# A change to a kernel

A Trainium2 kernel in Tile for eight cores. Each change is traced through the code before it is run; then its result is given, and at the end why.

## The inputs

From the reference program:

~~~python
D_MODEL = 1024
BATCH = 1
SEQ = 1024
DEPTH = 1
GRID_W = 64
D_CONV = 512
CONV_WIDTH = 31
N_HEADS = 8
HEAD_DIM = 64
D_ATTN = N_HEADS * HEAD_DIM
WIN_H_MAX = 8
WIN_W = 16
N_EXPERTS = 64
TOP_K = 8
N_GROUPS = 8
TOPK_GROUPS = 4
D_EXPERT = 256
D_SHARED = 256
ROUTE_SCALE = 2.5
DISPATCH_BLOCK = 128
EPS = 1e-6
SPLITS = (D_CONV, 2 * D_CONV, 2 * D_CONV + D_ATTN, 2 * D_CONV + 2 * D_ATTN,
          2 * D_CONV + 3 * D_ATTN, 2 * D_CONV + 3 * D_ATTN + D_MODEL)
D_IN = 2 * D_CONV + 3 * D_ATTN + 2 * D_MODEL
kernel_name = 'hybrid_conformer_natten_moe_block'
_drawn_inputs = setup_float32
def setup_float32(seed: int = 0) -> dict:
    key = jax.random.key(0)
    ks = jax.random.split(key, 24)
    L = DEPTH
    f32 = jnp.float32
    def nrm(k, shape, scale):
        return jax.random.normal(k, shape, f32) * scale
    return {
        'x': nrm(ks[0], (BATCH, SEQ, D_MODEL), 1.0),
        'norm_mix_g': 1.0 + nrm(ks[1], (L, D_MODEL), 0.02),
        'w_in': nrm(ks[2], (L, D_MODEL, D_IN), D_MODEL ** -0.5),
        'q_norm_g': 1.0 + nrm(ks[3], (L, HEAD_DIM), 0.02),
        'k_norm_g': 1.0 + nrm(ks[4], (L, HEAD_DIM), 0.02),
        'rpb': nrm(ks[5], (L, N_HEADS, 2 * WIN_H_MAX - 1, 2 * WIN_W - 1), 0.5),
        'conv_dw_w': nrm(ks[6], (L, CONV_WIDTH, 1, D_CONV), CONV_WIDTH ** -0.5),
        'conv_dw_b': nrm(ks[7], (L, D_CONV), 0.02),
        'conv_ln_g': 1.0 + nrm(ks[8], (L, D_CONV), 0.02),
        'conv_ln_b': nrm(ks[9], (L, D_CONV), 0.02),
        'w_conv_out': nrm(ks[10], (L, D_CONV, D_MODEL), D_CONV ** -0.5),
        'w_attn_out': nrm(ks[11], (L, D_ATTN, D_MODEL), D_ATTN ** -0.5),
        'w_o': nrm(ks[12], (L, D_MODEL, D_MODEL), D_MODEL ** -0.5),
        'norm_ffn_g': 1.0 + nrm(ks[13], (L, D_MODEL), 0.02),
        'w_router': nrm(ks[14], (L, D_MODEL, N_EXPERTS), D_MODEL ** -0.5),
        'router_bias': nrm(ks[15], (L, N_EXPERTS), 0.01),
        'w_exp_gate': nrm(ks[16], (L, N_EXPERTS, D_MODEL, D_EXPERT), D_MODEL ** -0.5),
        'w_exp_up': nrm(ks[17], (L, N_EXPERTS, D_MODEL, D_EXPERT), D_MODEL ** -0.5),
        'w_exp_down': nrm(ks[18], (L, N_EXPERTS, D_EXPERT, D_MODEL), D_EXPERT ** -0.5),
        'w_sh_gate': nrm(ks[19], (L, D_MODEL, D_SHARED), D_MODEL ** -0.5),
        'w_sh_up': nrm(ks[20], (L, D_MODEL, D_SHARED), D_MODEL ** -0.5),
        'w_sh_down': nrm(ks[21], (L, D_SHARED, D_MODEL), D_SHARED ** -0.5),
    }
def setup_float32(seed=0):
    import zlib
    import numpy as np
    out = dict(_drawn_inputs(seed))
    spreads = {}
    factors = {'q_norm_g': 2.783, 'k_norm_g': 2.877}
    for name, (base, spread) in spreads.items():
        noise = np.random.default_rng([zlib.crc32(name.encode()), seed]).standard_normal(out[name].shape)
        drawn = base * np.exp(spread * noise) if base else spread * noise
        out[name] = __import__('jax').numpy.asarray(drawn.astype(out[name].dtype))
    for name, factor in factors.items():
        out[name] = (out[name] * factor).astype(out[name].dtype)
    return out
def setup_inputs():
    return {k: jnp.asarray(v).astype(jnp.bfloat16) for k, v in setup_float32(0).items()}
~~~

## The kernel

This version passes the check below. Parts that the changes do not touch are left out, as marked.

~~~python
import numpy as np
import ml_dtypes
from concourse import bass, mybir
from concourse.replica_groups import get_cc_xor_peer_info
BF = mybir.dt.bfloat16
F16 = mybir.dt.float16
F32 = mybir.dt.float32
ALU = mybir.AluOpType
ACTF = mybir.ActivationFunctionType
AX = mybir.AxisListType
EPS = 1e-6
BIG = 1e30
C8 = ("core_a", "core_b", "hbm")
GROUP = [list(range(8))]
CAP = 32
FULL = CAP
LAST = 4
def input_shard_spec():
    return {
        "x": (None, C8, None),
        "rpb": (None, C8, None, None),
        "conv_dw_w": (None, None, None, C8),
        "conv_dw_b": (None, C8),
    }
def kernel(tc, ins, outs):
# ... lines 26 to 28 left out
    mm = nc.tensor.matmul
    V, A, G = nc.vector, nc.scalar, nc.gpsimd
    def after(inst, earlier):
        tc.add_manual_dep(inst.ins, earlier.ins.name,
                          mybir.DependencyInfo(mybir.DependencyClass.Sync, mybir.DependencyReason.DATA), reason="order")
    flow = []
    DEPTH = 3
    def bulk(out, in_):
        i = ld(out=out, in_=in_)
        if len(flow) >= DEPTH:
            after(i, flow[-DEPTH])
        flow.append(i)
        return i
    def bulk_rows(dst, src, step=128):
        k = src.shape[0] // 128
        q = step // 128
        v = src.rearrange("(k p) f -> p k f", p=128)
        for i in range(0, k, q):
            bulk(dst[:, i:i + q], v[:, i:i + q])
    def hold(trigger):
        flow.extend([trigger] * DEPTH)
    def exchange(dst, src, stream, behind=None, **pat):
        with tc.collective(replica_groups=GROUP, shared_outs=[dst], sems=1, stream=stream) as cc:
            inc = cc.remote_dma_broadcast_einops(dst, src, remote_sem=cc.sems[0], **pat)
            trigger = cc.last_trigger
            if behind is not None:
                tc.add_manual_dep(trigger.ins, behind.ins.name,
                                  mybir.DependencyInfo(mybir.DependencyClass.NoSync, mybir.DependencyReason.DATA), reason="order")
            cc.wait_inc(cc.sems[0], inc, acquire=[dst])
            return trigger
    def gather(moves, own):
        sems = [(tc.alloc_semaphore(f"arrived{q}", fresh=True), tc.alloc_semaphore(f"sent{q}", fresh=True)) for q, _, _, _ in moves]
        def engines(peer):
            return bin(peer.peer_dma_mask).count("1")
        def peer_of(logical, rank, arm):
            return get_cc_xor_peer_info(logical, rank, node_id_4=arm.node_id_4)
# ... lines 65 to 68 left out
        with tc.tile_critical(name=f"gather{moves[0][0]}", done=done):
            for arm in nc.gpsimd.switch_core_id(n=128):
                rank = arm.logical % 8
                for (q, dst, src, tile), (arrived, sent) in zip(moves, sems):
                    if rank:
# ... lines 74 to 76 left out
                        if engines(peer) < 16:
                            nc.gpsimd.sem_inc(sent, 16 - engines(peer))
                    else:
                        total = sum(engines(peer_of(arm.logical + r, r, arm)) for r in range(1, 8))
                        nc.gpsimd.sem_inc(sent, 16)
                        nc.gpsimd.sem_inc(arrived, 112 - total)
    with tc.sbuf_pool(name="persist", bufs=1) as pp:
# ... lines 84 to 86 left out
        def b1(shape, dt, name, slot=None):
            if slot is None:
                slot = order[turn[0] % len(order)]
                turn[0] += 1
            return ps.tile(shape, dt, name=name, tag=f"s{slot}", bufs=1)
        def b2(shape, dt, name):
            return ps.tile(shape, dt, name=name, tag="b2", bufs=2)
        lnd = pp.tile([128, 1], F32, name="lnd")
        xo = pp.tile([128, 1024], BF, name="xo")
        ld(out=xo[:], in_=ins["x"][0])
        gm1 = pp.tile([1, 1024], BF, name="gm1")
        expo = pp.tile([128, 8], F32, name="expo")
# ... lines 99 to 101 left out
        def const(arr, dt, name):
            t = pp.tile(list(arr.shape), dt, name=name)
            src = nc.inline_tensor(arr, name=name + "_c")
            lda(out=t[:], in_=src[:, :])
            return t
        shift = np.zeros((128, 36), np.float32)
        for r in range(124):
            if 0 <= r % 31 + 4 - r // 31 < 36:
                shift[r, r % 31 + 4 - r // 31] = 1.0
        c16 = const(np.concatenate([np.eye(128), np.tile(np.eye(32), (4, 1)), np.triu(np.ones((128, 128)), 1), shift,
                                    np.tile(np.arange(1, CAP + 1), (128, 1)), 2 * np.eye(128)], 1).astype(f16np), F16, "c16")
        id16, i32, tri, sh16, iot = c16[:, 0:128], c16[:, 128:160], c16[:, 160:288], c16[:, 288:324], c16[:, 324:324 + CAP]
        twoI = c16[:, 324 + CAP:452 + CAP]
        lda(out=gm1[:], in_=ins["norm_mix_g"][0:1, :])
        rpd = nc.dram_tensor("rpd", [17, 160], BF)
# ... lines 117 to 120 left out
        ones = pp.tile([128, 128], F16, name="ones")
        G.memset(ones[:], 1.0)
        wca = pp.tile([128, 8, 1024], BF, name="wca")
        wcv, wat = wca[:, 0:4], wca[:, 4:8]
        wo = pp.tile([128, 8, 1024], BF, name="wo")
        wsg = pp.tile([128, 8, 512], BF, name="wsg")
        wsd = pp.tile([128, 2, 1024], BF, name="wsd")
        wrt = pp.tile([128, 8, 64], BF, name="wrt")
        NPRE = 5
        weg = [pp.tile([128, 8, 512], BF, name=f"weg{e}") for e in range(NPRE)]
        wed = [pp.tile([128, 2, 1024], BF, name=f"wed{e}") for e in range(NPRE)]
        lnr = pp.tile([128, 2, 512], F16, name="lnr")
        gfb = pp.tile([128, 1024], BF, name="gfb")
        rbb = pp.tile([128, 64], BF, name="rbb")
        ctr = pp.tile([128, 8, 64], F16, name="ctr")
        atr = pp.tile([128, 8, 64], F16, name="atr")
        gr = pp.tile([128, 8, 256], F16, name="gr")
        z = pp.tile([128, 512], F16, name="z")
        zt = pp.tile([128, 512], F16, name="zt")
        zs = pp.tile([128, 512], F16, name="zs")
        cat = pp.tile([128, 8, 128], F16, name="cat")
        lnst = pp.tile([128, 16], F32, name="lnst")
        gh = pp.tile([128, 8], F32, name="gh")
        whl = lnr[:].rearrange("p i (k e) -> p i k e", e=64)
        with tc.manual_schedule(engines={mybir.EngineType.PE, mybir.EngineType.DVE, mybir.EngineType.Activation}):
            with tc.sbuf_pool(name="p1", bufs=1) as p1:
                wi = p1.tile([128, 8, 576], BF, name="wi")
                win = ins["w_in"][0].rearrange("(k p) f -> p k f", p=128)
                def wcols(parts):
                    return [ld(out=wi[:, :, off:off + width], in_=win[:, :, bass.ds(pid * width + base, width)])
                            for off, base, width in parts]
                wcols(((0, 1024, 64), (64, 1536, 64), (128, 2048, 64)))
                dwz = p1.tile([124, 2, 4, 32], BF, name="dwz")
# ... lines 154 to 157 left out
                cs = np.clip(cols - 8, 0, 48)
                inside = (cols[None, :] >= cs[:, None]) & (cols[None, :] < cs[:, None] + 16)
                msk = np.where(np.concatenate([inside, inside], 0), 0.0, BIG).astype(bf16np)
                flip = np.zeros((128, 128), np.float32)
                for i in range(64):
                    flip[63 - i, i] = flip[127 - i, 64 + i] = -1.0
                braw = p1.tile([128, 14, 64], BF, name="braw")
                junk = p1.tile([128, 512], F16, name="junk")
                junkv = p1.tile([128, 512], BF, name="junkv")
                ss = p1.tile([128, 2], F32, name="ss")
                A.activation(junk[:], xo[:, 0:512], ACTF.Square, scale=1.0 / 32, accum_out=ss[:, 0:1])
                V.tensor_tensor_reduce(out=junkv[:], in0=xo[:, 512:1024], in1=xo[:, 512:1024], scale=1.0 / 1024, scalar=0.0,
                                       op0=ALU.mult, op1=ALU.add, accum_out=ss[:, 1:2])
                rs = p1.tile([128, 1], F32, name="rs")
                V.tensor_scalar(rs[:], ss[:, 0:1], ss[:, 1:2], EPS, op0=ALU.add, op1=ALU.add)
                G.tensor_tensor(out=rs[:], in0=rs[:], in1=expo[:, 0:1], op=ALU.pow)
                gmb = b2([128, 2, 512], F32, "gmb")
                for i in range(2):
                    mm(gmb[:, i], lhsT=ones[0:1, :], rhs=gm1[:, i * 512:(i + 1) * 512], start=True, stop=True)
                hts, htos, hxs = [], [], []
                for i in range(2):
                    hx = p1.tile([128, 512], F16, name=f"hx{i}")
                    V.scalar_tensor_tensor(out=hx[:], in0=xo[:, i * 512:(i + 1) * 512], scalar=rs[:], in1=gmb[:, i],
                                           op0=ALU.mult, op1=ALU.mult)
                    hps = b1([128, 4, 128], F16, "hps", i)
                    for k in range(4):
                        nc.tensor.transpose(hps[:, k, :], hx[:, k * 128:(k + 1) * 128], id16)
                    hto = p1.tile([128, 512], F16, name=f"hto{i}")
                    A.copy(hto[:], hps[:].rearrange("p k t -> p (k t)"))
                    htos.append(hto)
                    hts.append(p1.tile([128, 8, 4, 128], F16, name=f"ht{i}"))
# ... lines 189 to 199 left out
                def hcol(k, lo, hi):
                    return hts[k // 4][:, lo:hi, k % 4, :]
                flow.append(trig)
                flow.extend([trig] * (DEPTH - 1))
# ... lines 204 to 210 left out
                qg = p1.tile([64, 2], BF, name="qg")
                ld(out=qg[:, 0:1], in_=ins["q_norm_g"][0].unsqueeze(1))
                ld(out=qg[:, 1:2], in_=ins["k_norm_g"][0].unsqueeze(1))
                dwb0 = p1.tile([128, 2], BF, name="dwb0")
                for i in range(4):
                    ld(out=dwb0[i * 32:(i + 1) * 32, :], in_=ins["conv_dw_b"][0].rearrange("(g c) -> c g", g=2))
                qgf = p1.tile([64, 1], F32, name="qgf")
                dwb = p1.tile([128, 2], F32, name="dwb")
                def warm(n, ptile):
                    for _ in range(n):
                        mm(ptile[:, 0:512], lhsT=id16, rhs=xo[:, 0:512], start=True, stop=True)
                warm(13, b2([128, 512], F32, "warm"))
                for c in ((320, 2560, 128), (448, 3584, 128)):
                    for i in wcols((c,)):
# ... lines 225 to 228 left out
                lnb = p1.tile([128, 2, 512], BF, name="lnb")
                bulk(lnb[:, 0], ins["conv_ln_g"][0:1, :].to_broadcast([128, 512]))
                bulk(lnb[:, 1], ins["conv_ln_b"][0:1, :].to_broadcast([128, 512]))
                bulk_rows(wo, ins["w_o"][0])
                bulk(gfb[:], ins["norm_ffn_g"][0:1, :].to_broadcast([128, 1024]))
                bulk(rbb[:], ins["router_bias"][0:1, :].to_broadcast([128, 64]))
                bulk(wrt[:], ins["w_router"][0].rearrange("(k p) f -> p k f", p=128))
                bulk_rows(wsg[:, :, 0:256], ins["w_sh_gate"][0], 512)
                bulk_rows(wsg[:, :, 256:512], ins["w_sh_up"][0], 512)
                def expert_loads(g, d, first):
                    loads = []
                    for dst, name in ((g[:, :, 0:256], "w_exp_gate"), (g[:, :, 256:512], "w_exp_up")):
                        src = ins[name][0].rearrange("e (k p) f -> p e k f", p=128)
                        for k in (0, 4):
                            loads.append((dst[:, k:k + 4], src[:, bass.ds(first, 1), k:k + 4].rearrange("p e k f -> p (e k) f")))
                    src = ins["w_exp_down"][0].rearrange("e (k p) f -> p e k f", p=128)
                    for k in range(2):
                        loads.append((d[:, k:k + 1], src[:, bass.ds(first, 1), k:k + 1].rearrange("p e k f -> p (e k) f")))
                    return loads
                def load_expert(e):
                    for dst, src in expert_loads(weg[e], wed[e], pid * 8 + e):
                        bulk(dst, src)
                qkf = p1.tile([128, 8, 128], F32, name="qkf")
                qn = p1.tile([128, 8, 128], F16, name="qn")
                vt = p1.tile([128, 8, 64], F16, name="vt")
                qT = p1.tile([64, 1024], F16, name="qT")
                kT = p1.tile([64, 1024], F16, name="kT")
                qss = p1.tile([128, 16], F32, name="qss")
                qrs = p1.tile([128, 16], F32, name="qrs")
                wtab = p1.tile([128, 2, 36], F16, name="wtab")
                diag = p1.tile([128, 72, 32], F16, name="diag")
                vps = b1([128, 8, 64], F32, "vps", 2)
                qk = [b1([128, 8, 64], F32, "qk0", 3), b1([128, 8, 64], F32, "qk1", 0)]
                wps = b1([128, 72], F32, "wps", 1)
                def proj_qk(i, ks):
                    for t in range(i * 4, i * 4 + 4):
                        for k in ks:
                            mm(qk[i][:, t % 4 * 2:t % 4 * 2 + 2, :].rearrange("p a b -> p (a b)"), lhsT=hcol(k, t, t + 1), rhs=wi[:, k, 0:128],
                               start=(k == 0 and t % 4 == 0), stop=(k == 7 and t % 4 == 3), skip_group_check=True)
                def proj_v(ks):
                    for t in range(8):
                        for k in ks:
                            mm(vps[:, t, :], lhsT=hcol(k, t, t + 1), rhs=wi[:, k, 128:192],
                               start=(k == 0 and t == 0), stop=(k == 7 and t == 7), skip_group_check=True)
                def make_diag(g):
                    V.tensor_tensor(out=diag[:, g * 36:g * 36 + 36], in0=i32.unsqueeze(1).to_broadcast([128, 36, 32]),
                                    in1=wtab[:, g].unsqueeze(2).to_broadcast([128, 36, 32]), op=ALU.mult)
                for kh in range(2):
# ... lines 277 to 280 left out
                    if kh == 0:
                        for g in range(2):
                            mm(wps[:, g * 36:g * 36 + 36], lhsT=dwz[:, g].rearrange("p a b -> p (a b)"), rhs=sh16[0:124, :], start=g == 0,
                               stop=g == 1, skip_group_check=True)
                        V.tensor_scalar(wtab[:].rearrange("p g j -> p (g j)"), wps[:], 0.5, None, op0=ALU.mult)
                        make_diag(0)
                u = p1.tile([128, 2, 264], F16, name="u")
                V.memset(u[:, :, 0:4], 0.0)
                V.memset(u[:, :, 260:264], 0.0)
                uu = p1.tile([64, 1024], F16, name="uu")
                bt = p1.tile([128, 14, 64], BF, name="bt")
                bi = p1.tile([128, 9, 64], BF, name="bi")
                def square_qk(i):
                    A.activation(qkf[:, i * 4:i * 4 + 4, :].rearrange("p a b -> p (a b)"), qk[i][:].rearrange("p a b -> p (a b)"),
                                 ACTF.Square, scale=0.125)
                def rms_qk(i):
                    s8 = slice(i * 8, i * 8 + 8)
                    V.tensor_reduce(out=qss[:, s8], in_=qkf[:, i * 4:i * 4 + 4, :].rearrange("p a (b d) -> p (a b) d", d=64),
                                    axis=AX.X, op=ALU.add)
                    V.tensor_scalar(qss[:, s8], qss[:, s8], EPS, None, op0=ALU.add)
                    G.tensor_tensor(out=qrs[:, s8], in0=qss[:, s8], in1=expo[:, 0:8], op=ALU.pow)
                def norm_qk(i):
                    V.tensor_tensor(out=qn[:, i * 4:i * 4 + 4, :].rearrange("p a (b d) -> p (a b) d", d=64), in0=qk[i][:],
                                    in1=qrs[:, i * 8:i * 8 + 8].unsqueeze(2).to_broadcast([128, 8, 64]), op=ALU.mult)
                def transpose_qk(i):
                    tps = b1([128, 4, 128], F16, "tps", 3)
                    for t in range(4):
                        nc.tensor.transpose(tps[:, t, :], qn[:, i * 4 + t, :], id16)
                    cl = slice(i * 512, i * 512 + 512)
                    A.activation(qT[:, cl], tps[0:64].rearrange("p a b -> p (a b)"), ACTF.Copy, scale=qgf[:])
                    V.tensor_copy(kT[:, cl], tps[64:128].rearrange("p a b -> p (a b)"))
                aps = {}
                def proj_conv(h, ks):
                    if h not in aps:
                        aps[h] = b1([128, 512], F32, f"aps{h}", 1 + h)
                    for k in ks:
                        mm(aps[h][:], lhsT=wi[:, k, 192:320], rhs=hcol(k, h * 4, h * 4 + 4), start=k == 0, stop=k == 7)
                ths = {}
                def gate_conv(h):
                    ths[h] = p1.tile([64, 512], F16, name="th", bufs=2)
                    A.activation(ths[h][:], aps[h][64:128], ACTF.Tanh, scale=0.5)
                def gated(h):
                    V.scalar_tensor_tensor(out=uu[:, h * 512:(h + 1) * 512], in0=ths[h][:], scalar=1.0, in1=aps[h][0:64],
                                           op0=ALU.add, op1=ALU.mult)
                def phases(g):
                    for p in range(4):
                        V.tensor_copy(u[p * 32:(p + 1) * 32, g, 4:260], uu[g * 32:g * 32 + 32, bass.ds(p, 256, step=4)])
                def conv(g):
                    for j in range(9):
                        mm(cps[:, g * 256:(g + 1) * 256], lhsT=diag[:, g * 36 + j * 4:g * 36 + j * 4 + 4, :].rearrange("p q c -> p (q c)"),
                           rhs=u[:, g, j:j + 256], start=(g == 0 and j == 0), stop=(g == 1 and j == 8), skip_group_check=True)
                square_qk(0)
                A.copy(vt[:], vps[:])
# ... lines 334 to 340 left out
                gate_conv(0)
                fps = b2([128, 2, 512], F32, "fps")
                for h in range(2):
                    mm(fps[:, h, 0:448].rearrange("p (a b) -> p a b", a=7), lhsT=flt, rhs=braw[:, h * 7:h * 7 + 7, :], start=True, stop=True)
                for h in range(2):
                    V.tensor_tensor(out=bt[:, h * 7:h * 7 + 7, :], in0=fps[:, h, 0:448].rearrange("p (a b) -> p a b", a=7),
# ... lines 347 to 352 left out
                oa = p1.tile([128, 8, 64], F16, name="oa")
                blk = {}
                def rows(b):
                    if b < 2:
                        return 0, 8, bt[:, 6 - 2 * b:14 - 2 * b, :]
                    if b < 6:
                        return 2 * b - 4, 9, bi[:]
                    return 8, 8, bt[:, 14 - 2 * b:22 - 2 * b, :]
                def att_scores(b):
                    r0, nr, bias = rows(b)
                    n = nr * 64
                    sps = b2([128, 1024], F32, "sps")
                    mm(sps[:, 0:512], lhsT=qT[:, b * 128:(b + 1) * 128], rhs=kT[:, r0 * 64:r0 * 64 + 512], start=True, stop=True)
                    if nr == 9:
                        mm(sps[:, 512:576], lhsT=qT[:, b * 128:(b + 1) * 128], rhs=kT[:, r0 * 64 + 512:r0 * 64 + 576], start=True, stop=True)
                    blk[b] = sps
                def att_exp(b):
                    r0, nr, bias = rows(b)
                    n, sps = nr * 64, blk[b]
                    sm = p1.tile([128, 576], F32, name="sm", bufs=2)
                    mn = p1.tile([128, 1], F32, name="mn", bufs=2)
                    V.tensor_tensor_reduce(out=sm[:, 0:n], in0=sps[:, 0:n], in1=bias.rearrange("p a b -> p (a b)"), scale=1.0, scalar=3e38,
                                           op0=ALU.add, op1=ALU.min, accum_out=mn[:])
                    pe = p1.tile([128, 576], F16, name="pe", bufs=3)
                    sume = p1.tile([128, 1], F32, name="sume", bufs=3)
                    A.activation(pe[:, 0:n], sm[:, 0:n], ACTF.Exp, scale=-1.0, bias=mn[:], accum_out=sume[:])
                    blk[b] = (pe, sume)
                def att_transpose(b):
                    r0, nr, _ = rows(b)
                    pe, sume = blk[b]
                    pps = b1([128, 5, 128], F16, "pps")
                    for i in range(4):
                        nc.tensor.transpose(pps[:, i, :], pe[:, i * 128:(i + 1) * 128], id16)
                    if nr == 9:
                        nc.tensor.transpose(pps[0:64, 4, :], pe[:, 512:576], id16)
                    pT = p1.tile([128, 5, 128], F16, name="pT", bufs=2)
                    V.tensor_copy(pT[:, 0:4, :], pps[:, 0:4, :])
                    if nr == 9:
                        V.tensor_copy(pT[0:64, 4, :], pps[0:64, 4, :])
                    rec = p1.tile([128, 1], F32, name="rec", bufs=2)
                    V.reciprocal(rec[:], sume[:])
                    blk[b] = (pT, rec)
                def att_out(b):
                    r0, nr, _ = rows(b)
                    pT, rec = blk[b]
                    ops = b1([128, 64], F32, "ops")
                    for i in range(4):
                        mm(ops[:], lhsT=pT[:, i, :], rhs=vt[:, r0 // 2 + i, :], start=i == 0, stop=(i == 3 and nr == 8))
                    if nr == 9:
                        mm(ops[:], lhsT=pT[0:64, 4, :], rhs=vt[0:64, r0 // 2 + 4, :], start=False, stop=True)
                    A.activation(oa[:, b, :], ops[:], ACTF.Copy, scale=rec[:])
                gt = p1.tile([128, 8, 2, 128], F16, name="gt")
                gates = [(m, h, k) for m in range(2) for h in range(2) for k in range(8)]
                gtile = {}
                def gate_steps(n):
                    for m, h, k in gates[:n]:
                        if k == 0:
                            gtile[0] = b1([128, 512], F32, "gps", 0)
                        gps = gtile[0]
                        mm(gps[:], lhsT=wi[:, k, 320 + m * 128:448 + m * 128], rhs=hcol(k, h * 4, h * 4 + 4),
                           start=k == 0, stop=k == 7)
                        if k == 7:
                            A.activation(gt[:, h * 4:(h + 1) * 4, m, :], gps[:].rearrange("p (a b) -> p a b", a=4), ACTF.Tanh, scale=0.5)
                    del gates[:n]
                cv = p1.tile([64, 1024], F16, name="cv")
                cvp = p1.tile([128, 2, 256], F16, name="cvp")
                def conv_phases(g):
                    for p in range(4):
                        (G if g == 0 else V).tensor_copy(cv[g * 32:(g + 1) * 32, bass.ds(3 - p, 256, step=4)], cvp[p * 32:(p + 1) * 32, g])
                proj_conv(1, range(5))
                att_scores(0)
                proj_conv(1, range(5, 8))
                gate_conv(1)
                att_exp(0)
                gated(0)
                att_scores(1)
                att_exp(1)
                gated(1)
                transpose_qk(1)
                V.tensor_copy(dwb[:], dwb0[:])
                gate_steps(8)
                cps = None
                c2 = ctr[:].rearrange("p r f -> p (r f)")
                for b in range(8):
                    if b < 7:
                        att_transpose(b)
                    if b == 6:
                        att_transpose(7)
                    if b + 2 < 8:
                        att_scores(b + 2)
                        att_exp(b + 2)
                    if b == 0:
                        phases(0)
                        phases(1)
                    if b == 1:
                        cps = b1([128, 512], F32, "cps")
                        conv(0)
                        conv(1)
                        for g in range(2):
                            A.activation(cvp[:, g], cps[:, g * 256:(g + 1) * 256], ACTF.Identity, bias=dwb[:, g:g + 1])
                        conv_phases(0)
                        conv_phases(1)
                    else:
                        if b == 5:
                            V.tensor_scalar(z[:], c2, lnst[:, 8:9], lnst[:, 11:12], op0=ALU.subtract, op1=ALU.mult)
                            V.tensor_tensor(out=z[:], in0=z[:], in1=lnr[:, 0], op=ALU.mult)
                            V.tensor_tensor(out=z[:], in0=z[:], in1=lnr[:, 1], op=ALU.add)
                            A.activation(zt[:], z[:], ACTF.Tanh)
                        gate_steps(8 if b == 5 else 4)
                    if b == 7:
                        wg = p1.tile([128, 8, 64], F32, name="wg")
                        gps2 = b1([128, 8], F32, "gps2")
                        for k in range(8):
                            mm(gps2[:, k:k + 1], lhsT=gfb[0:1, k * 128:(k + 1) * 128], rhs=ones[0:1, 0:1], start=k == 0, stop=k == 7,
                               skip_group_check=True)
                        xT1 = b2([128, 4, 128], F32, "xT1")
                        xT2 = b2([128, 2, 128], F32, "xT2")
                        xT3 = b1([128, 2, 128], F32, "xT3", 0)
                        def xT(c, w=1):
                            if c >= 6:
                                return xT3[:, c - 6:c - 6 + w, :]
                            if c >= 4:
                                return xT2[:, c - 4:c - 4 + w, :]
                            return xT1[:, c:c + w, :]
                        for c in range(8):
                            mm(xT(c)[:, 0], lhsT=xo[:, c * 128:(c + 1) * 128], rhs=twoI, start=c in (0, 4, 6), stop=False, skip_group_check=True)
                        p4 = b1([128, 4, 128], F16, "p4")
                        for k in range(4):
                            nc.tensor.transpose(p4[:, k, :], zs[:, k * 128:(k + 1) * 128], id16)
                        V.tensor_copy(cat[:, 0:4, :], p4[:])
                        V.tensor_scalar(gh[:], gps2[:], 0.5, None, op0=ALU.mult)
                        V.tensor_tensor(out=wg[:], in0=wrt[:], in1=gh[:].unsqueeze(2).to_broadcast([128, 8, 64]), op=ALU.mult)
                        V.tensor_copy(whl[:, 0], wg[:])
                        V.tensor_tensor(out=whl[:, 1], in0=wg[:], in1=whl[:, 0], op=ALU.subtract)
                    att_out(b)
                    if b == 2:
                        ctp = b1([128, 8, 64], F16, "ctp")
                        for j in range(8):
                            nc.tensor.transpose(ctp[:, j, :], cv[:, j * 128:(j + 1) * 128], id16[0:64, 0:64])
                        ct = p1.tile([128, 8, 64], F16, name="ct")
                        V.tensor_copy(ct[:], ctp[:])
                        exchange(ctr[:], ct[:], "A", rearrange="R p S f -> S p R f")
                    if b == 4:
                        V.tensor_scalar(lnr[:], lnb[:], 0.5, None, op0=ALU.mult)
                        V.bn_stats(lnst[:, 0:6], c2)
                        V.bn_aggr(lnst[:, 8:10], lnst[:, 0:6])
                        V.tensor_scalar(lnst[:, 10:11], lnst[:, 9:10], EPS, None, op0=ALU.add)
                        lnp = G.tensor_tensor(out=lnst[:, 11:12], in0=lnst[:, 10:11], in1=expo[:, 0:1], op=ALU.pow)
                    if b == 6:
                        V.scalar_tensor_tensor(out=zs[:], in0=zt[:], scalar=1.0, in1=z[:], op0=ALU.add, op1=ALU.mult)
                    if b == 5:
                        exchange(gr[:], gt[:].rearrange("p s m t -> p s (m t)"), "C", behind=lnp, rearrange="R p S f -> S p R f")
                hold(exchange(atr[:], oa[:], "B", rearrange="R p S f -> S p R f"))
                for e in range(2):
                    load_expert(e)
                bulk_rows(wsd, ins["w_sh_down"][0])
                load_expert(2)
            with tc.sbuf_pool(name="p2", bufs=1, reuse_waits="tile") as p2:
                weg.append(p2.tile([128, 8, 512], BF, name="weg5"))
                wed.append(p2.tile([128, 2, 1024], BF, name="wed5"))
                for t in (wca, wo):
                    weg.append(t[:, 0:4].rearrange("p a (b f) -> p (a b) f", b=2))
                    wed.append(t[:, 4:6])
                ycs = []
                for hf in range(2):
                    if hf == 1:
                        a2 = atr[:].rearrange("p r f -> p (r f)")
                        p5 = b1([128, 4, 128], F16, "p5")
                        for k in range(4):
                            nc.tensor.transpose(p5[:, k, :], a2[:, k * 128:(k + 1) * 128], id16)
                        A.copy(cat[:, 4:8, :], p5[:])
                        mT = p2.tile([128, 8, 128], F16, name="mT")
                    yc = b1([128, 4, 128], F32, "yc")
                    for j in range(4):
                        c0 = (hf * 4 + j) * 128
                        for k in range(4):
                            mm(yc[:, j, :], lhsT=wcv[:, k, c0:c0 + 128], rhs=cat[:, k, :], start=k == 0, stop=k == 3)
                    ycs.append(yc)
                t1s = []
                for hf in range(2):
                    t1 = p2.tile([128, 4, 128], F16, name=f"t1{hf}")
                    V.scalar_tensor_tensor(out=t1[:], in0=gr[:, hf * 4:hf * 4 + 4, 0:128], scalar=1.0, in1=ycs[hf][:], op0=ALU.add, op1=ALU.mult)
                    t1s.append(t1)
                for hf in range(2):
                    ya = b1([128, 4, 128], F32, "ya")
                    for j in range(4):
                        c0 = (hf * 4 + j) * 128
                        for k in range(4):
                            mm(ya[:, j, :], lhsT=wat[:, k, c0:c0 + 128], rhs=cat[:, 4 + k, :], start=k == 0, stop=k == 3)
                    t2 = p2.tile([128, 4, 128], F16, name="t2", bufs=2)
                    V.scalar_tensor_tensor(out=t2[:], in0=gr[:, hf * 4:hf * 4 + 4, 128:256], scalar=1.0, in1=ya[:], op0=ALU.add, op1=ALU.mult)
                    V.tensor_tensor(out=mT[:, hf * 4:hf * 4 + 4, :], in0=t1s[hf][:], in1=t2[:], op=ALU.add)
                i64f = p2.tile([128, 64], F32, name="i64f")
                G.iota(i64f[:], pattern=[[1, 64]], base=0, channel_multiplier=0, allow_small_or_imprecise_dtypes=True)
                rbh = p2.tile([128, 64], F32, name="rbh")
                V.tensor_scalar(rbh[:], rbb[:], 0.5, None, op0=ALU.add)
                x2 = p2.tile([128, 1024], F32, name="x2")
                h2 = p2.tile([128, 1024], BF, name="h2")
                x2T = cat
                h2T = p2.tile([128, 8, 128], F16, name="h2T")
                sq = p2.tile([128, 8, 128], BF, name="sq")
                lps = b1([128, 64], F32, "lps")
                ssp = b1([128, 1], F32, "ssp")
                def mix(cs, js):
                    for j in js:
                        for c in cs:
                            mm(xT(c)[:, 0], lhsT=wo[:, j, c * 128:(c + 1) * 128], rhs=mT[:, j, :], start=False, stop=j == 7,
                               skip_group_check=True)
                def piece(cs):
                    c = slice(cs[0], cs[-1] + 1)
                    A.activation(sq[:, c, :], xT(cs[0], len(cs)), ACTF.Square, scale=0.5)
                    V.tensor_scalar(x2T[:, c, :], xT(cs[0], len(cs)), 0.5, None, op0=ALU.mult)
                def logits(cs):
                    for c in cs:
                        mm(ssp[:], lhsT=sq[:, c, :], rhs=ones[:, 0:1], start=c == 0, stop=c == 7, skip_group_check=True)
                    if cs[-1] == 7:
                        token_rows(1)
                    for c in cs:
                        for i in range(2):
                            mm(lps[:], lhsT=x2T[:, c, :], rhs=whl[:, i, c, :], start=c == 0 and i == 0, stop=c == 7 and i == 1, skip_group_check=True)
                xps = [b2([128, 512], F32, f"xps{n}") for n in range(2)]
                rows2 = [(n, j) for n in range(2) for j in range(-1, 8)]
                def token_rows(count):
                    for n, j in rows2[:count]:
                        hs = slice(n * 512, (n + 1) * 512)
                        mm(xps[n][:], lhsT=twoI if j < 0 else mT[:, j, :], rhs=xo[:, hs] if j < 0 else wo[:, j, hs], start=j < 0, stop=j == 7)
                        if j == 7 and n == 0:
                            A.activation(x2[:, hs], xps[n][:], ACTF.Copy, scale=0.5)
                    del rows2[:count]
# ... lines 582 to 592 left out
                s1 = p2.tile([128, 1], F32, name="s1")
                V.tensor_scalar(s1[:], ssp[:], 1.0 / 1024, EPS, op0=ALU.mult, op1=ALU.add)
                r2 = p2.tile([128, 1], F32, name="r2")
                pw = G.tensor_tensor(out=r2[:], in0=s1[:], in1=expo[:, 0:1], op=ALU.pow)
                r2h = p2.tile([128, 1], F32, name="r2h")
                ph = G.tensor_scalar(r2h[:], r2[:], 0.5, None, op0=ALU.mult)
                sc = p2.tile([128, 64], F32, name="sc")
                A.activation(sc[:], lps[:], ACTF.Tanh, scale=r2[:])
                hg = G.tensor_tensor(out=h2T[:], in0=x2T[:], in1=gh[:].unsqueeze(2).to_broadcast([128, 8, 128]), op=ALU.mult)
                tc.add_manual_dep(hg.ins, ph.ins.name,
                                  mybir.DependencyInfo(mybir.DependencyClass.NoSync, mybir.DependencyReason.DATA), reason="order")
                A.activation(x2[:, 512:1024], gfb[:, 0:512], ACTF.Copy, scale=r2[:])
                token_rows(12)
                G.tensor_tensor(out=h2[:, 0:512], in0=x2[:, 0:512], in1=x2[:, 512:1024], op=ALU.mult)
                wsum = p2.tile([128, 1], F32, name="wsum")
                wt = p2.tile([128, 64], F32, name="wt")
                wt16 = p2.tile([128, 64], F16, name="wt16")
                hr2 = p2.tile([128, 1], F32, name="hr2")
                bs = p2.tile([128, 64], F32, name="bs")
                V.scalar_tensor_tensor(out=bs[:], in0=sc[:], scalar=0.5, in1=rbh[:], op0=ALU.mult, op1=ALU.add)
                m8 = p2.tile([128, 8, 8], F32, name="m8")
                for g in range(8):
                    V.max(out=m8[:, g, :], in_=bs[:, g * 8:(g + 1) * 8])
                gs = p2.tile([128, 8], F32, name="gs")
# ... lines 617 to 619 left out
                g8 = p2.tile([128, 8], F32, name="g8")
# ... lines 621 to 625 left out
                sel = p2.tile([128, 64], F16, name="sel")
                V.tensor_scalar(sel[:], bs[:], g8[:, 7:8], None, op0=ALU.is_ge)
                V.scalar_tensor_tensor(out=wt[:], in0=sel[:], scalar=1.0, in1=sc[:], op0=ALU.mult, op1=ALU.mult, accum_out=wsum[:])
                V.reciprocal(wsum[:], wsum[:])
                V.tensor_scalar(wt16[:], wt[:], wsum[:], 1.25, op0=ALU.mult, op1=ALU.mult)
                pos = b1([128, 2, 64], F32, "pos")
                mm(pos[:, 0], lhsT=tri, rhs=sel[:], start=True, stop=True)
                mm(pos[:, 1], lhsT=ones[:], rhs=sel[:], start=True, stop=True)
                cnt = p2.tile([128, 64], F32, name="cnt")
                A.copy(cnt[:], pos[:, 1])
                token_rows(8)
                pm1 = p2.tile([128, 64], F16, name="pm1")
                V.scalar_tensor_tensor(out=pm1[:], in0=pos[:, 0], scalar=1.0, in1=sel[:], op0=ALU.add, op1=ALU.mult)
                psa_pool.__exit__(None, None, None)
                psb_pool = tc.psum_pool(name="psb", bufs=1, reuse_waits="tile")
                ps2 = psb_pool.__enter__()
                def bm(shape, dt, name):
                    return ps2.tile(shape, dt, name=name, tag="m", bufs=4)
                acc = [ps2.tile([128, 512], F32, name=f"acc{n}") for n in range(2)]
                gp, up = (ps2.tile([128, 2, 256], F32, name=n) for n in ("gp", "up"))
                xrs = [p2.tile([128, 8, 8, CAP], BF, name=f"xr{i}")[:] for i in range(2)]
                xrs.append(wca[:, 6:8].rearrange("p a f -> p (a f)").rearrange("p (r k a) -> p r k a", r=8, k=8))
                yrs = [p2.tile([128, 2, 1024], F16, name=f"yr{i}")[:] for i in range(2)]
# ... lines 649 to 651 left out
                def onehot(e):
                    oh = p2.tile([128, 8, CAP], BF, name="oh", bufs=3)
                    V.tensor_tensor(out=oh[:], in0=iot.unsqueeze(1).to_broadcast([128, 8, CAP]),
                                    in1=pm3[:, :, e:e + 1].to_broadcast([128, 8, CAP]), op=ALU.is_equal)
                    ohs[e] = oh
                def dispatch(e, odd=0, also=None):
                    oh = ohs[e]
                    xs = p2.tile([128, 8, 8, CAP], BF, name="xs", bufs=2)
                    for k2 in range(4):
                        xp = bm([128, 2, 256], F32, "xp")
                        for i in range(2):
                            k = k2 * 2 + i
                            mm(xp[:, i, :], lhsT=h2[:, k * 128:(k + 1) * 128], rhs=oh[:].rearrange("p s a -> p (s a)"), start=True, stop=True)
                        dst = xs[:, :, k2 * 2:k2 * 2 + 2, :].rearrange("p s k a -> p k s a")
                        src = xp[:].rearrange("p k (s a) -> p k s a", s=8)
                        if k2 % 2 == odd:
                            A.copy(dst, src)
                        else:
                            V.tensor_copy(dst, src)
                        if also is not None and k2 == 0:
                            also()
                    xr = xrs[e % 3]
                    t = exchange(xr.rearrange("p r k a -> p r (k a)"), xs[:].rearrange("p s k a -> p s (k a)"), "A",
                                 rearrange="R p S f -> S p R f")
                    state[e] = [xr]
                    return t
                def weigh(e):
                    woh = p2.tile([128, 8, CAP], F16, name="woh", bufs=2)
                    V.tensor_tensor(out=woh[:], in0=ohs[e][:], in1=wt3[:, :, e:e + 1].to_broadcast([128, 8, CAP]), op=ALU.mult)
                    ohs[e] = woh
                def weigh_t(e):
                    wps2 = bm([128, 2, 128], F16, "wps2")
                    for b in range(2):
                        nc.tensor.transpose(wps2[:, b, :], ohs[e][:].rearrange("p s (a b) -> p b (s a)", b=2)[:, b, :], id16)
                    woT = p2.tile([128, 2, 128], F16, name="woT", bufs=4)
                    A.copy(woT[:], wps2[:])
                    state[e].append(woT)
                def shapes(e):
                    return [nc.tensor.shape_register(4 + (e % 2) * 2 + i) for i in range(2)]
                def set_shapes(e):
                    ne = nc.tensor.value_load(most[0:1, e:e + 1], min_val=1, max_val=CAP)
                    nc.tensor.move_shape(shapes(e), [[(1, ne), (8 * CAP, 8)], [(1, ne), (CAP, 8)]])
                def expert_up(e):
# ... lines 695 to 702 left out
                    th = p2.tile([128, 2, 256], F16, name="eth", bufs=2)
                    A.activation(th[:], gp[:], ACTF.Tanh, scale=0.5)
                    sg = p2.tile([128, 2, 256], F32, name="esg", bufs=2)
                    V.scalar_tensor_tensor(out=sg[:], in0=th[:], scalar=1.0, in1=gp[:], op0=ALU.add, op1=ALU.mult)
                    ac = p2.tile([128, 2, 8, CAP], F16, name="eac", bufs=4)
                    V.tensor_tensor(out=ac[:].rearrange("p f s a -> p f (s a)"), in0=sg[:], in1=up[:], op=ALU.mult)
                    state[e].append(ac)
                def expert_down(e, behind):
                    ac = state[e][1]
                    av = ac[:].rearrange("p f s (a b) -> p f b (s a)", b=2)
                    y = p2.tile([128, 2, 1024], F16, name="y", bufs=2)
                    yr = yrs[e % 3]
                    for b in range(2):
                        for n in range(2):
# ... lines 717 to 719 left out
                            if n == 0:
                                A.copy(y[:, b, 0:512], yp[:])
                            else:
                                V.tensor_copy(y[:, b, 512:1024], yp[:])
                    exchange(yr, y[:], "B", behind, rearrange="R (S a) b f -> S (R a) b f")
                    state[e].append(yr)
                def combine(e):
                    woT, yr = state[e][2], state[e][3]
                    for n in range(2):
                        for b in range(2):
                            mm(acc[n][:], lhsT=woT[:, b, :], rhs=yr[:, b, n * 512:(n + 1) * 512], start=False, stop=False,
                               skip_group_check=True)
                cov = p2.tile([128, 64], F32, name="cov")
                over = p2.tile([128, 1], F32, name="over")
                overi = p2.tile([128, 1], mybir.dt.int32, name="overi")
                V.scalar_tensor_tensor(out=cov[:], in0=pos[:, 1], scalar=float(FULL), in1=ones[:, 0:64], op0=ALU.is_gt, op1=ALU.mult, accum_out=over[:])
                onehot(0)
                V.tensor_copy(overi[:, 0:1], over[:])
                V.scalar_tensor_tensor(out=h2[:, 512:1024], in0=xps[1][:], scalar=r2h[:], in1=gfb[:, 512:1024], op0=ALU.mult, op1=ALU.mult)
                cntr = p2.tile([128, 8, 8], F32, name="cntr")
                exchange(cntr[:], cnt[:].rearrange("p (s e) -> p s e", s=8), "C", rearrange="R p S f -> S p R f")
                most = p2.tile([128, 8], mybir.dt.int32, name="most")
                A.activation(x2[:, 512:1024], xps[1][:], ACTF.Copy, scale=0.5)
                mostf = p2.tile([128, 8], F32, name="mostf")
                def counts():
                    V.tensor_reduce(mostf[:], cntr[:].rearrange("p r e -> p e r"), axis=AX.X, op=ALU.max)
                    V.tensor_scalar(most[:], mostf[:], 1.0, float(CAP), op0=ALU.max, op1=ALU.min)
                first = dispatch(0, 1, counts)
                for t in (gp, up):
                    A.activation(t[:].rearrange("p a b -> p (a b)"), xo[:, 0:512], ACTF.Copy, scale=0.0)
                onehot(1)
                sgu = bm([128, 512], F32, "sgu")
# ... lines 752 to 755 left out
                sth = p2.tile([128, 256], F16, name="sth")
                sg = p2.tile([128, 256], F32, name="sg")
                sact = p2.tile([128, 256], F16, name="sact")
                sT = p2.tile([128, 2, 128], F16, name="sT")
                flag = nc.values_load(overi[0:1, 0:1], min_val=0, max_val=64)
                with tc.If(flag > 0):
                    wov = p2.tile([128, 64], F32, name="wov")
                    V.scalar_tensor_tensor(out=wov[:], in0=pm1[:], scalar=float(FULL), in1=wt16[:], op0=ALU.is_gt, op1=ALU.mult)
                    jo = p2.tile([128, 64], F32, name="jo")
                    mx = p2.tile([128, 8], F32, name="mx")
                    ix = p2.tile([128, 8], mybir.dt.uint32, name="ix")
                    ixf = p2.tile([128, 1], F32, name="ixf")
                    wcol = p2.tile([128, 1], F32, name="wcol")
                    with tc.For_i(0, flag, 1):
                        V.max(out=mx[:], in_=cov[:])
                        V.max_index(out=ix[:], in_max=mx[:], in_values=cov[:])
                        V.tensor_copy(ixf[:], ix[:, 0:1])
                        V.tensor_scalar(jo[:], i64f[:], ixf[:], None, op0=ALU.is_equal)
                        which = nc.sync.value_load(ix[0:1, 0:1], min_val=0, max_val=63)
                        og, od_ = weg[3], wed[3]
# ... lines 776 to 804 left out
                for e in range(LAST):
# ... lines 806 to 813 left out
                    if e == 0:
                        for f in range(2):
                            for n in range(2):
                                mm(acc[n][:], lhsT=sT[:, f, :], rhs=wsd[:, f, n * 512:(n + 1) * 512], start=f == 0, stop=False,
                                   skip_group_check=True)
                    weigh_t(e)
                    if e >= 2:
# ... lines 821 to 841 left out
                for q in range(4):
                    o = (q % 2) * ne * 512
                    ylast.append(weg[1 + q // 2][:].rearrange("p a f -> p (a f)")[:, o:o + ne * 512].rearrange("p (g f) -> p g f", f=256))
                    yrlast.append(weg[3 + q // 2][:].rearrange("p a f -> p (a f)")[:, o:o + ne * 512].rearrange("p (g f) -> p g f", f=256))
                    outp.append(gfb[:, q * 256:(q + 1) * 256])
                def down_piece(q, part=range(ne)):
                    for i in part:
# ... lines 849 to 860 left out
                def combine_piece(q):
                    n, lo = q // 2, (q % 2) * 256
                    for i, e in enumerate(fin):
                        for b in range(2):
                            mm(acc[n][:, lo:lo + 256], lhsT=state[e][2][:, b, :], rhs=yrlast[q][:, i * 2 + b, :], start=False,
                               stop=e == 7 and b == 1, skip_group_check=True)
                    V.tensor_tensor(out=outp[q], in0=acc[n][:, lo:lo + 256], in1=x2[:, q * 256:(q + 1) * 256], op=ALU.add)
                od = outs[0][0].rearrange("(r p) f -> p r f", p=128)
                late = [wsd, wed[0], wed[1], wsg]
                def place(q):
                    return late[q][:].rearrange("p a f -> p (a f)")[:, 0:2048].rearrange("p (r f) -> p r f", r=8)
                def send_out(*qs):
                    gather([(q, place(q), outp[q], late[q]) for q in qs], gfb)
                    for q in qs:
                        ld(out=od[:, 0, q * 256:(q + 1) * 256], in_=outp[q])
                        ld(out=od[:, 1:8, q * 256:(q + 1) * 256], in_=place(q)[:, 1:8])
# ... lines 877 to 888 left out
~~~

## The check

Each version is built for the chip and then run in the instruction-level simulator with its race detector on. The run must end, and the outputs must be finite and agree with the reference within bounds. A version can fail by a data race, a semaphore race, a deadlock, NaN or inf, wrong values, a read of memory that it has not written, or a refusal by the build. The simulator fills memory that was never written with NaN and refuses most reads of bytes that still belong to an earlier tile. Tile gives a tile its slot at its first write; tiles of one tag take their slots in the order in which the code first writes them, while other ready work may be reordered; a deadlock over slots is found when the kernel is built.

## Change 1, to the kernel above

~~~diff
--- before.py
+++ after.py
@@ -438,6 +438,23 @@
                         att_transpose(b)
                     if b == 6:
                         att_transpose(7)
+                        wg = p1.tile([128, 8, 64], F32, name="wg")
+                        gps2 = b1([128, 8], F32, "gps2")
+                        for k in range(8):
+                            mm(gps2[:, k:k + 1], lhsT=gfb[0:1, k * 128:(k + 1) * 128], rhs=ones[0:1, 0:1], start=k == 0, stop=k == 7,
+                               skip_group_check=True)
+                        V.tensor_scalar(gh[:], gps2[:], 0.5, None, op0=ALU.mult)
+                        xT1 = b2([128, 4, 128], F32, "xT1")
+                        xT2 = b2([128, 2, 128], F32, "xT2")
+                        xT3 = b1([128, 2, 128], F32, "xT3", 0)
+                        def xT(c, w=1):
+                            if c >= 6:
+                                return xT3[:, c - 6:c - 6 + w, :]
+                            if c >= 4:
+                                return xT2[:, c - 4:c - 4 + w, :]
+                            return xT1[:, c:c + w, :]
+                        for c in range(8):
+                            mm(xT(c)[:, 0], lhsT=xo[:, c * 128:(c + 1) * 128], rhs=twoI, start=c in (0, 4, 6), stop=False, skip_group_check=True)
                     if b + 2 < 8:
                         att_scores(b + 2)
                         att_exp(b + 2)
@@ -457,34 +474,21 @@
                             V.tensor_scalar(z[:], c2, lnst[:, 8:9], lnst[:, 11:12], op0=ALU.subtract, op1=ALU.mult)
                             V.tensor_tensor(out=z[:], in0=z[:], in1=lnr[:, 0], op=ALU.mult)
                             V.tensor_tensor(out=z[:], in0=z[:], in1=lnr[:, 1], op=ALU.add)
+                        gate_steps(8 if b == 5 else 4)
+                        if b == 5:
                             A.activation(zt[:], z[:], ACTF.Tanh)
-                        gate_steps(8 if b == 5 else 4)
                     if b == 7:
-                        wg = p1.tile([128, 8, 64], F32, name="wg")
-                        gps2 = b1([128, 8], F32, "gps2")
-                        for k in range(8):
-                            mm(gps2[:, k:k + 1], lhsT=gfb[0:1, k * 128:(k + 1) * 128], rhs=ones[0:1, 0:1], start=k == 0, stop=k == 7,
-                               skip_group_check=True)
-                        xT1 = b2([128, 4, 128], F32, "xT1")
-                        xT2 = b2([128, 2, 128], F32, "xT2")
-                        xT3 = b1([128, 2, 128], F32, "xT3", 0)
-                        def xT(c, w=1):
-                            if c >= 6:
-                                return xT3[:, c - 6:c - 6 + w, :]
-                            if c >= 4:
-                                return xT2[:, c - 4:c - 4 + w, :]
-                            return xT1[:, c:c + w, :]
-                        for c in range(8):
-                            mm(xT(c)[:, 0], lhsT=xo[:, c * 128:(c + 1) * 128], rhs=twoI, start=c in (0, 4, 6), stop=False, skip_group_check=True)
                         p4 = b1([128, 4, 128], F16, "p4")
                         for k in range(4):
                             nc.tensor.transpose(p4[:, k, :], zs[:, k * 128:(k + 1) * 128], id16)
                         V.tensor_copy(cat[:, 0:4, :], p4[:])
-                        V.tensor_scalar(gh[:], gps2[:], 0.5, None, op0=ALU.mult)
                         V.tensor_tensor(out=wg[:], in0=wrt[:], in1=gh[:].unsqueeze(2).to_broadcast([128, 8, 64]), op=ALU.mult)
                         V.tensor_copy(whl[:, 0], wg[:])
                         V.tensor_tensor(out=whl[:, 1], in0=wg[:], in1=whl[:, 0], op=ALU.subtract)
-                    att_out(b)
+                    if b < 7:
+                        att_out(b)
+                    if b == 6:
+                        att_out(7)
                     if b == 2:
                         ctp = b1([128, 8, 64], F16, "ctp")
                         for j in range(8):
~~~

### Trace

1. Hunks in order.
   - b == 6, after `att_transpose(7)`: gains the `wg` tile call, `gps2` (rotating b1 slot), eight `gfb` matmuls, the write of `gh`, `xT1`/`xT2` (tag b2), `xT3` (tag s0), `def xT`, and eight `twoI` matmuls.
   - b == 5: the `zt` Tanh goes behind `gate_steps(8)`.
   - b == 7: the moved lines leave; `p4`, `cat`, `wg` and `whl` stay.
   - `att_out(7)` runs at b == 6, behind `att_out(6)`.

2. Does `gate_steps` still need slot 0 once `xT3` holds it? There are 2·2·8 = 32 gates. Eight run before the loop, then b=0, 2, 3, 4 take 4 each (24), and b=5 takes 8 (32). At b=6 and b=7, `gates[:n]` is empty. The last `gps` is filled whole at b=5 and read by the `gt` Tanh, which precedes every b=6 instruction on ACT. `xT3` therefore waits only for an earlier ACT read.

3. Are both b2 slots free for `xT1` and `xT2`? `att_scores(b + 2)` stops at b=5 with block 7. `sps` 6 and 7 are read by the `tensor_tensor_reduce` in `att_exp` at b=4 and b=5, earlier on DVE. From fps on, the first-write order is fps, sps0..7, xT1, xT2, then `xps`, as before. No score tile follows `xT1`.

4. Rotation of b1, counted by turn. The loop takes pps0=0, ops0=1, pps1=2, cps=3, ops1=4, pps2=5, ops2=6, ctp=7, then 8 to 13 for blocks 3 to 5. At b=6, pps6=14 and pps7=15. Formerly: ops6=16, gps2=17, p4=18, ops7=19, p5=20. Now: gps2=16, ops6=17, ops7=18, p4=19, p5=20. The total is equal, so p5, yc, ya, lps, ssp and pos keep their slots. `order` itself is in a left-out line. Since xT3 was already held across p4 to the second ya (turns 18 to 24), those turns avoid slot 0; only turn 17 newly falls under it. A short cycle has no zero anywhere; the printed lines do not settle more.

5. Could the reordered rotation block engines that run in written order? For a cycle of three, gps2 takes the slot of ops5 (13), ops6 that of pps6, ops7 that of pps7, and p4 that of gps2. Releases: ops5 by ACT at b=5; pps6 and pps7 by DVE copies written before `gh`; gps2 by the `gh` write, before DVE's copy of p4. PE reaches ops6 after gps2 and the xT matmuls, none of which waits for ops6. Each wait points backward.

6. Does `att_out(7)` have its data? `att_transpose(7)` sets `blk[7] = (pT, rec)` at b == 6. `pT` and `rec` have bufs=2, so blocks 6 and 7 coexist. `rows(7)` gives nr=8, so the four-matmul path closes with stop at i=3. `oa[:, 7, :]` is written before exchange "B". Block 7 is skipped at b == 7, so it is neither missing nor doubled.

7. The b=5 swap: the Tanh needs `z`, finished by DVE just above, and needs no data of a gate. The gate ACT needs `gps` from PE, which needs no `zt`. The only reader, `zs` at the end of b == 6, still comes after `zt`. Exchange "C" still has `gt` complete and `lnp` issued at b == 4.

8. Are the earlier reads loaded? `gfb` arrives by `bulk`, chained on `trig` and earlier loads, ahead of `hold(exchange(atr...))`. No load there waits for b=6 or exchange "B". `xo` and `twoI` are old constants. `gh` has one writer; its readers are at b=7 and in `hg`.

9. Accumulation bits. The Trainium skill's PSUM page says `first_mm` clears the whole 2 KiB bank over the written quadrants, and later unflagged matmuls overwrite where the bit is clear. `start=c in (0, 4, 6)` opens one bank each: c=1..3, 5 and 7 find clear bits. b2 holds no later tile until `xps`, after release, so the partial sums reach `mix` intact; the extra holding time covers only ops6 and ops7, which sit on other tags, subject to step 4. `gh` reads the gps2 bank, not an xT bank, and Tile serializes same-bank pairs of two engines within a tile.

10. Names and space: `wg` is allocated at b=6 and first written at b=7, with its `gh` read behind the `gh` write on DVE. `xT` is still defined before `piece`. No byte is added to SBUF or PSUM. `zs` is written at the end of b=6, before the p4 transposes.

11. The riskiest new access is `xT3` on slot 0 two trips earlier; `del gates[:n]`, empty after b=5, closes it. The residue is the unseen `order` at turn 17. A pass is forecast.

Verdict before the run: it passes the check (chance of passing: 91 in 100).

### Result

The version passed the check.

## Why change 1 passed

A near version deadlocked:

~~~text
concourse.bass_interp.DeadlockException: Deadlock detected!
Tile p4_798 (needed by I-799, InstMatmult from kernel.py::482) is waiting for a slot of tag 's2' of pool 'psa' (bufs=1); all of that tag's slots are held by gps2_765.
If the tiles on a line above must be live at the same time, raise bufs= for their tag or give some of them another tag.
Core 0, ins I-800, InstMatmult from kernel.py::482 deadlocked waiting for instruction I-799, InstMatmult from kernel.py::482 to start in instruction I-800
Core 0, ins I-801, InstMatmult from kernel.py::482 deadlocked waiting for instruction I-800, InstMatmult from kernel.py::482 to start in instruction I-801
[cut]
~~~

From that version to this one:

~~~diff
--- before.py
+++ after.py
@@ -444,4 +444,5 @@
                             mm(gps2[:, k:k + 1], lhsT=gfb[0:1, k * 128:(k + 1) * 128], rhs=ones[0:1, 0:1], start=k == 0, stop=k == 7,
                                skip_group_check=True)
+                        V.tensor_scalar(gh[:], gps2[:], 0.5, None, op0=ALU.mult)
                         xT1 = b2([128, 4, 128], F32, "xT1")
                         xT2 = b2([128, 2, 128], F32, "xT2")
@@ -482,5 +483,4 @@
                             nc.tensor.transpose(p4[:, k, :], zs[:, k * 128:(k + 1) * 128], id16)
                         V.tensor_copy(cat[:, 0:4, :], p4[:])
-                        V.tensor_scalar(gh[:], gps2[:], 0.5, None, op0=ALU.mult)
                         V.tensor_tensor(out=wg[:], in0=wrt[:], in1=gh[:].unsqueeze(2).to_broadcast([128, 8, 64]), op=ALU.mult)
                         V.tensor_copy(whl[:, 0], wg[:])
~~~

The place that could most easily have broken is the one-slot tag that `gps2` and `p4` share. The message names it: `p4` waits for a slot of tag 's2' with bufs=1, held by `gps2`. A `gps2` slot comes free only once its last reader has been placed, and that reader is `V.tensor_scalar(gh[:], gps2[:], 0.5, None, op0=ALU.mult)`.

In the near version this line stood after `V.tensor_copy(cat[:, 0:4, :], p4[:])`. DVE is in the engine set of `tc.manual_schedule`, so its instructions keep written order. The `gh` read therefore stood behind a copy of `p4`, `p4` needed the slot of `gps2`, and the slot needed the `gh` read: a cycle, found at build.

In this version the `gh` line follows the `gps2` matmuls directly, ahead of the `p4` transposes and copy, so the release points backward.

The kernel before the change kept `gh` behind the `p4` copy safely, because `p4` was then the next tile of the b1 rotation after `gps2` (`xT3`, between them, names slot 0) and took another slot. Moving `gps2` up and `att_out(7)` ahead puts `ops6` and `ops7` between them, and with three turns' distance `p4` lands on the same tag. A rotation of three tags gives this; the `order` line is left out, and it is the message that shows the shared tag.

On a chip. No chip run of this version is shown, and a pass in the simulator leaves that open.

The trace in hindsight. The forecast was right. Step 5 decided it: it put `p4` on the slot of `gps2` for a cycle of three and closed it by "the `gh` write, before DVE's copy of p4", the line the near version misplaced. Its length of three was a supposition, since `order` is left out; the message supports it.

Step 9 stands: a tile takes its slot at its first write, so `xps`, whose `tile()` calls are made while `xT1` and `xT2` hold the two b2 slots, takes one only after a release; the first printed call that writes it, `token_rows(1)`, sits inside `logits`. That order rests partly on left-out lines. Step 4's doubt about turn 17 is settled for this build. Step 4 is false in "p5=20": the first `yc` is allocated before `p5`, so `yc` takes turn 20 and `p5` turn 21, before the change and after it; the equal total, and so the conclusion, holds. Step 11 is false in "two trips earlier": `xT3` moves from b == 7 to b == 6, one trip; and the near version shows that the riskier place was the slot that `p4` inherits from `gps2`. Steps 1 to 3, 6 to 8 and 10 stand.

To carry over. When a tile's allocation moves within a rotation of single-slot PSUM tags, recount which later tile inherits its slot, and check that its last read is written before any instruction on that same in-order engine that depends on the inheriting tile.
